# A change to a kernel

A Trainium2 kernel in raw Bass. Each change is traced through the code before it is run; then its result is given, and at the end why.

## The inputs

From the reference program:

~~~python
D_MODEL = 1024
BATCH = 1
SEQ = 256
DEPTH = 1
CONV_WIDTH = D_MODEL
CONV_K = 3
RWKV_HEAD = 64
RWKV_HEADS = D_MODEL // RWKV_HEAD
RWKV_WIDTH = RWKV_HEADS * RWKV_HEAD
DECAY_LORA = 64
AAA_LORA = 64
GATE_LORA = 160
N_EXPERTS = 32
TOP_K = 4
D_FF = D_MODEL
SWIGLU_ALPHA = 1.702
SWIGLU_LIMIT = 7.0
MOE_BLOCK = 256
NORM_EPS = 1e-5
GN_EPS = 64e-5
CONV_COLS = 3 * CONV_WIDTH
RWKV_COLS = 3 * RWKV_WIDTH + DECAY_LORA + AAA_LORA + GATE_LORA
GATE_COLS = 2 * D_MODEL
PROJ_COLS = CONV_COLS + RWKV_COLS + GATE_COLS
kernel_name = "hybrid_conv_rwkv7_moe_block"
_drawn_inputs = setup_inputs
def setup_inputs(seed: int = 0) -> dict:
    key = jax.random.key(seed)
    ks = jax.random.split(key, 24)
    L = DEPTH
    nrm = lambda k, shape, scale: jax.random.normal(k, shape, jnp.float32) * scale
    return {
        "x": nrm(ks[0], (BATCH, SEQ, D_MODEL), 1.0),
        "norm_mix_g": 1.0 + nrm(ks[1], (L, D_MODEL), 0.02),
        "w_in": nrm(ks[2], (L, D_MODEL, PROJ_COLS), D_MODEL ** -0.5),
        "conv_w": nrm(ks[3], (L, CONV_K, CONV_WIDTH), CONV_K ** -0.5),
        "shift_mu": jax.random.uniform(ks[4], (L, RWKV_COLS), jnp.float32),
        "decay_w0": jax.random.uniform(ks[5], (L, RWKV_WIDTH), jnp.float32, minval=-6.0, maxval=-1.0),
        "decay_w2": nrm(ks[6], (L, DECAY_LORA, RWKV_WIDTH), 0.1 * DECAY_LORA ** -0.5),
        "iclr_a0": nrm(ks[7], (L, RWKV_WIDTH), 0.5),
        "iclr_a2": nrm(ks[8], (L, AAA_LORA, RWKV_WIDTH), 0.1 * AAA_LORA ** -0.5),
        "gate_g2": nrm(ks[9], (L, GATE_LORA, RWKV_WIDTH), GATE_LORA ** -0.5),
        "k_k": 0.85 + nrm(ks[10], (L, RWKV_WIDTH), 0.02),
        "k_a": 1.0 + nrm(ks[11], (L, RWKV_WIDTH), 0.02),
        "r_k": nrm(ks[12], (L, RWKV_HEADS, RWKV_HEAD), 0.1),
        "ln_x_g": 1.0 + nrm(ks[13], (L, RWKV_WIDTH), 0.02),
        "ln_x_b": nrm(ks[14], (L, RWKV_WIDTH), 0.01),
        "w_out": nrm(ks[15], (L, D_MODEL, D_MODEL), D_MODEL ** -0.5),
        "norm_ffn_g": 1.0 + nrm(ks[16], (L, D_MODEL), 0.02),
        "router_w": nrm(ks[17], (L, D_MODEL, N_EXPERTS), D_MODEL ** -0.5),
        "router_b": nrm(ks[18], (L, N_EXPERTS), 0.01),
        "exp_w1": nrm(ks[19], (L, N_EXPERTS, D_MODEL, 2 * D_FF), D_MODEL ** -0.5),
        "exp_b1": nrm(ks[20], (L, N_EXPERTS, 2 * D_FF), 0.01),
        "exp_w2": nrm(ks[21], (L, N_EXPERTS, D_FF, D_MODEL), D_FF ** -0.5),
        "exp_b2": nrm(ks[22], (L, N_EXPERTS, D_MODEL), 0.01),
        "norm_final_g": 1.0 + nrm(ks[23], (D_MODEL,), 0.02),
    }
def setup_inputs(seed=0):
    import zlib
    import numpy as np
    out = dict(_drawn_inputs(seed))
    spreads = {}
    factors = {'decay_w2': 8.0,
     'k_k': 3.589,
     'k_a': 4.402,
     'ln_x_g': 3.316,
     'ln_x_b': 5.148,
     'exp_b1': 8.0,
     'exp_b2': 8.0,
     'norm_final_g': 2.9}
    for name, (base, spread) in spreads.items():
        noise = np.random.default_rng([zlib.crc32(name.encode()), seed]).standard_normal(out[name].shape)
        drawn = base * np.exp(spread * noise) if base else spread * noise
        out[name] = __import__('jax').numpy.asarray(drawn.astype(out[name].dtype))
    for name, factor in factors.items():
        out[name] = (out[name] * factor).astype(out[name].dtype)
    return out
~~~

## The kernel

This version passes the check below. Parts that the changes do not touch are left out, as marked.

~~~python
from contextlib import ExitStack
import numpy as np
import concourse.bass as bass
from concourse import mybir
ALU = mybir.AluOpType
ACT = mybir.ActivationFunctionType
F32 = mybir.dt.float32
BF16 = mybir.dt.bfloat16
I32 = mybir.dt.int32
U32 = mybir.dt.uint32
AX_X = mybir.AxisListType.X
P = 128
T = 256
D = 1024
TT = T // P
KT = D // P
HEAD = 64
E = 32
TOP = 4
CAP = 64
NORM_EPS, GN_EPS = 1e-5, 64e-5
ALPHA, LIMIT = 1.702, 7.0
KAPPA = float(np.exp(-0.5))
FAR = 1.0e4
COL_GB, COL_GC, COL_XIN = 0, D, 2 * D
COL_R, COL_K, COL_V = 3 * D, 4 * D, 5 * D
COL_LORA = 6 * D
LORA = 288
COL_GATE_CONV = COL_LORA + LORA
COL_GATE_RWKV = COL_GATE_CONV + D
CHUNK = 512
CONSTS = ["ident", "above", "above_eq", "below", "below16", "above16", "pair16", "pair32", "pair64",
          "head_ones", "ones", "slot", "expert", "pick"]
C_AT = {n: i * P for i, n in enumerate(CONSTS)}
PARAMS = [("norm_mix_g", 8), ("mu_r", 8), ("mu_k", 8), ("mu_v", 8), ("mu_lora", 3), ("w0", 8), ("a0", 8),
# ... lines 36 to 40 left out
NPAR = _n
def constants():
    p, f = np.arange(P)[:, None], np.arange(P)[None, :]
    pair = lambda b: (p // (2 * b) == f // (2 * b)) & (p // b % 2 == 0) & (f // b % 2 == 1)
    same16 = p // 16 == f // 16
    m = {
        "ident": p == f, "above": f > p, "above_eq": f >= p, "below": f < p,
        "below16": (f < p) & same16, "above16": (f > p) & same16,
        "pair16": pair(16), "pair32": pair(32), "pair64": pair(64),
        "head_ones": p // HEAD == f // HEAD, "ones": p == p + 0 * f,
        "slot": f % CAP + 0 * p, "expert": f % E + 0 * p, "pick": (p % E == f % E) & (p < 3 * E),
    }
    return np.concatenate([np.asarray(m[n], np.float32) for n in CONSTS], axis=1)
def build(nc, x, w_in, w_out, norm_ffn_g, norm_final_g, w2, a2, g2, router_w, router_b,
          exp_w1, exp_b1, exp_w2, exp_b2, params, consts, out):
    with ExitStack() as ctx:
        def sb(name, shape, dt=F32):
            return ctx.enter_context(nc.sbuf_tensor(name, shape, dt))
        def sem(name):
            return ctx.enter_context(nc.semaphore(name))
# ... lines 61 to 67 left out
        Y = SW
# ... lines 69 to 75 left out
        zb = sb("zb", [P, 2, 4 * HEAD])
# ... lines 77 to 81 left out
        C = lambda n, w=P: cst[:, C_AT[n]:C_AT[n] + w]
        pc = lambda n, m, h=P: par[0:h, P_AT[n] + m:P_AT[n] + m + 1]
        ps = [ctx.enter_context(nc.psum_tensor(f"ps{i}", [P, 512], F32)) for i in range(8)]
        ubuf = lambda i, half: flat(i)[:, 1024 * half:1024 * half + 1024].rearrange("p (l n) -> p l n", l=2)
        mL, mA, mAT, mAK = ubuf(i_XN, 0), ubuf(i_XN, 1), ubuf(i_CS, 0), ubuf(i_CS, 1)
        mRK, mRB, mP, mPT = ubuf(i_TMP, 0), ubuf(i_TMP, 1), ubuf(i_GC, 0), ubuf(i_GC, 1)
        mE = ubuf(i_GB, 0)
# ... lines 89 to 98 left out
        late_in = sem("late_in")
        gffn_in = sem("gffn_in")
        h3_cast = sem("h3_cast")
        h3_left = sem("h3_left")
        expert_in = [sem(f"expert_in{i}") for i in range(12)]
        merged = sem("merged")
        dve_chain = sem("dve_chain")
# ... lines 106 to 120 left out
        pe_l = [sem(f"pe_l{i}") for i in range(2)]
        dve_l = [sem(f"dve_l{i}") for i in range(2)]
        act_l = [sem(f"act_l{i}") for i in range(2)]
        z_done = [sem(f"z_done{i}") for i in range(2)]
        z_taken = [sem(f"z_taken{i}") for i in range(2)]
# ... lines 126 to 133 left out
        dve_h = sem("dve_h")
        act_h = sem("act_h")
        pe_h = sem("pe_h")
# ... lines 137 to 159 left out
        NIN = len(stream)
        stream += [(w_out, 0, CHUNK), (w_out, CHUNK, CHUNK)]
        def chunk(n):
            s = 2 * (n % 3)
            return ring[:, s:s + 2, :].rearrange("p s c -> p (s c)").rearrange("p (k c) -> p k c", k=KT)
        def chunk_in(n):
            return slot_in[2 * (n % 3)], 16 * (n // 3 + 1)
# ... lines 167 to 169 left out
        N_SHIFT = 27
        def blocks_until(n):
            last = max(i for i, blk in enumerate(blocks) if blk[0] == n)
            return last + 1 + (3 * KT if last >= N_SHIFT else 0)
        NPE, ND, NA = 18, 16, 8
        def flat_ring(i):
            return ring[:, i]
        def shifted(b):
            n, _, h = blocks[b]
            if b < 3:
                return CS[0:h, b, :]
            return (Kt, R, V)[(b - 3) // 8][:, (b - 3) % 8, :]
        SLOT = [2, 3, 11, 6, 7, 8, 9, 10, 0, 1, 4, 5]
        HB = flat(i_XN).rearrange("p (t d) -> p t d", t=TT)
        HN = flat(i_CS).rearrange("p (t d) -> p t d", t=TT)
        HNT = arr(flat(i_TMP))
        H3 = work[:, i_GC:i_GC + 2].rearrange("p a n -> p (a n)")[:, 0:3072].bitcast(BF16).rearrange(
            "p (t s d) -> p t s d", t=TT, s=3)
        h3tmp = (flat(i_GB)[:, 1024:2048], btok[:])
# ... lines 189 to 198 left out
        rw = late[:, 0:KT * E].rearrange("p (k e) -> p k e", k=KT)
        rb = late[:, 256:256 + E]
        lg = late[:, 320:320 + TT * E].rearrange("p (t e) -> p t e", t=TT)
# ... lines 202 to 204 left out
        ge = sb("ge", [P, TT, 8])
# ... lines 206 to 210 left out
        cnt = sb("cnt", [P, 8])
# ... lines 212 to 215 left out
        block = ctx.enter_context(nc.Block())
        @block.sync
        def _(sp):
            for t in range(TT):
                sp.dma_start(flat(i_G2)[:, t * D:(t + 1) * D], x[0, t * P:(t + 1) * P, :]).then_inc(x_in[t], 16)
            sp.dma_start(cst[:], consts).then_inc(const_in, 16)
            sp.dma_start(par[:], params).then_inc(const_in, 16)
            for n, (w, c0, width) in enumerate(stream):
                if n >= 3:
                    sp.wait_ge(blk_done, blocks_until(n - 3))
                s, _ = chunk_in(n)
                sp.dma_start(chunk(n)[:, :, 0:width],
                             w[0].rearrange("(k p) n -> p k n", p=P)[:, :, c0:c0 + width]).then_inc(s, 16)
                if n == 2:
                    sp.dma_start(flat(i_GB)[0:64, 0:D], w2[0]).then_inc(lora_in, 16)
                    sp.dma_start(flat(i_GB)[64:128, 0:D], a2[0]).then_inc(lora_in, 16)
                    sp.dma_start(flat(i_GB)[:, D:2 * D], g2[0, 0:P]).then_inc(lora_in, 16)
                    sp.dma_start(flat(i_XI)[0:32, 0:D], g2[0, P:P + 32]).then_inc(lora_in, 16)
            def load_expert(e, it):
                for j in range(12):
                    sp.wait_ge(w_used, it * 12 + j + 1)
                    if j < 8:
                        src = exp_w1[0, bass.ds(e, 1), j * P:(j + 1) * P, :].rearrange("a p n -> p (a n)")
                        dst = ring[:, SLOT[j], :]
                    else:
                        src = exp_w2[0, bass.ds(e, 1), (j - 8) * 2 * P:(j - 7) * 2 * P, :].rearrange(
                            "a (s p) n -> p (a s) n", p=P)
                        dst = ring[:, SLOT[j], :].rearrange("p (s n) -> p s n", s=2)
                    sp.dma_start(dst, src).then_inc(expert_in[j], 16)
            with sp.Fori(0, E) as e:
                load_expert(e, e)
            sp.wait_ge(rounds_in, 1)
            n_rounds = sp.value_load(rounds[0:1, 0:1], min_val=1, max_val=4)
            with sp.If(n_rounds > 1):
                with sp.Fori(1, n_rounds) as r:
                    with sp.Fori(0, E) as e:
                        load_expert(e, r * E + e)
            with sp.Else():
                sp.nop()
            for t in range(TT):
                sp.wait_ge(out_ready, t + 1)
                sp.dma_start(out[0, t * P:(t + 1) * P, :], HB[:, t, :]).then_inc(out_done, 16)
            sp.wait_ge(out_done, 16 * TT)
        @block.tensor
        def _(pe):
# ... lines 261 to 271 left out
            def bank_free(b):
                if b < 4:
                    pe.wait_ge(xn_ready, KT)
                elif b - 4 < N_SHIFT:
                    pe.wait_ge(blk_shifted, b - 3)
                else:
                    pe.wait_ge(blk_copied, b - 3 - N_SHIFT)
            def project(b, n, c0, width):
                bank_free(b)
                s, v = chunk_in(n)
                pe.wait_ge(s, v)
                for k in range(KT):
                    last = mm(ps[b % 4][0:width, 0:T], chunk(n)[:, k, c0:c0 + width], XN[:, k, :],
                              start=k == 0, stop=k == KT - 1)
                last.then_inc(blk_done, 1)
            def half_sums(src, banks):
                for i, b in enumerate(banks):
                    last = mm(ps[b][:, :], C("head_ones"), src[:, 512 * i:512 * i + 512], start=True, stop=True)
                last.then_inc(pe_sum, 1)
            def head_sums(src, banks):
                for i, b in enumerate(banks):
                    last = mm(ps[b][:, :], C("head_ones"), src[:, 512 * i:512 * i + 512], start=True, stop=True)
                last.then_inc(pe_sum, 1)
# ... lines 295 to 334 left out
            U4 = lambda t, i: t[:, i * P:(i + 1) * P]
            Q4 = lambda t, i: t[:, i * HEAD:(i + 1) * HEAD]
            tok = lambda c: slice(c * P, (c + 1) * P)
            def four(c, bank, lhs, rhs):
                for i in range(4):
                    last = mm(ps[4 * c + bank][:, i * P:(i + 1) * P], lhs(i), rhs(i), start=True, stop=True)
                return last
            def head(arr_, bt, c):
                rows, m0 = slice(64 * (bt % 2), 64 * (bt % 2) + 64), 4 * (bt // 2)
                return lambda i: arr_[rows, m0 + i, tok(c)]
            u = lambda arr_, c: (lambda i: U4(arr_[:, c, :], i))
            def first(bt, c):
                if bt:
                    pe.wait_ge(dve_l[c], bt * ND)
                    pe.wait_ge(act_l[c], bt * NA)
                four(c, 0, head(AA, bt, c), head(KK, bt, c))
                four(c, 1, head(KK, bt, c), head(AA, bt, c)).then_inc(pe_l[c], 1)
            def second(bt, c):
                if bt:
                    pe.wait_ge(y_taken[c], bt)
                    if not c:
                        pe.wait_ge(s_taken, bt)
                four(c, 2, head(Kt, bt, c), head(KK, bt, c))
                four(c, 3, head(Kt, bt, c), head(R, bt, c)).then_inc(pe_l[c], 1)
            for c in range(2):
                first(0, c)
            second(0, 0)
            for bt in range(4):
# ... lines 363 to 382 left out
                for c in range(2):
                    pe.wait_ge(act_l[c], bt * NA + 1)
                    pe.wait_ge(dve_l[c], bt * ND + 6)
                    four(c, 3, u(mP, c), u(mE, c)).then_inc(pe_l[c], 1)
                for c in range(2):
                    pe.wait_ge(act_l[c], bt * NA + 2)
                    four(c, 1, u(mPT, c), u(mP, c))
                    four(c, 2, u(mP, c), u(mPT, c)).then_inc(pe_l[c], 1)
                for c in range(2):
                    pe.wait_ge(act_l[c], bt * NA + 3)
                    pe.wait_ge(dve_l[c], bt * ND + 8)
                    four(c, 3, u(mA, c), u(mE, c)).then_inc(pe_l[c], 1)
                if bt == 2:
                    pe.wait_ge(y_centred, 1)
                    half_sums(yt, (0, 4))
                for c in range(2):
                    pe.wait_ge(act_l[c], bt * NA + 4)
                    four(c, 1, u(mAT, c), u(mA, c)).then_inc(pe_l[c], 1)
                for c in range(2):
                    pe.wait_ge(act_l[c], bt * NA + 5)
                    pe.wait_ge(dve_l[c], bt * ND + 9)
                    four(c, 3, u(mP, c), u(mE, c)).then_inc(pe_l[c], 1)
                if bt == 2:
                    pe.wait_ge(y_var, 1)
                for lv in range(3):
                    for c in range(2):
                        pe.wait_ge(dve_l[c], bt * ND + 10 + 2 * lv)
                        for i in range(4):
                            last = nc.tensor.transpose(U4(ps[4 * c], i), U4(mE[:, c, :], i), C("ident"))
                        last.then_inc(pe_l[c], 1)
                    for c in range(2):
                        four(c, 1, u(mL, c), u(mE, c)).then_inc(pe_l[c], 1)
                    for c in range(2):
                        pe.wait_ge(act_l[c], bt * NA + 6 + lv)
                        pe.wait_ge(dve_l[c], bt * ND + 11 + 2 * lv)
                        four(c, 2, u(mPT, c), u(mP, c)).then_inc(pe_l[c], 1)
                def product_z(c):
                    if c:
                        pe.wait_ge(s_taken, bt + 1)
                    for i in range(4):
                        z = Q4(ps[4 * c + 3], i)
                        last = mm(z, U4(mAK[:, c, :], i), vtok[:, c, hcol(i)], start=True, stop=not c)
                        if c:
                            last = mm(z, KK[rows, m0 + i, tok(1)], st[rows, m0 + i, :], start=False, stop=True)
                    last.then_inc(z_done[c], 1)
                def product_u(c):
                    pe.wait_ge(z_taken[c], bt + 1)
                    for i in range(4):
                        last = mm(Q4(ps[4 * c + 3], 4 + i), U4(mE[:, c, :], i), Q4(zb[:, c, :], i), start=True, stop=True)
                    last.then_inc(u_made[c], 1)
                def product_y(c):
                    pe.wait_ge(u_taken[c], bt + 1)
                    pe.wait_ge(dve_l[c], bt * ND + 16)
                    for i in range(4):
                        o = ps[4 * c + 2][rows, i * P:(i + 1) * P]
                        mm(o, Q4(ub[:, c, :], i), U4(mRB[:, c, :], i), start=True, stop=False)
                        last = mm(o, vtok[:, c, hcol(i)], U4(mRK[:, c, :], i), start=False, stop=not c)
                        if c:
                            last = mm(o, st[rows, m0 + i, :], R[rows, m0 + i, tok(1)], start=False, stop=True)
                    last.then_inc(y_made[c], 1)
                product_z(0)
                pe.wait_ge(dve_l[0], bt * ND + 16)
                product_u(0)
                if bt < 3:
# ... lines 447 to 455 left out
                if bt < 3:
                    first(bt + 1, 1)
                pe.wait_ge(dve_l[1], bt * ND + 16)
                product_u(1)
                if bt < 3:
# ... lines 461 to 465 left out
            half_sums(flat(i_SW)[:, 1024:2048], (4, 5))
            def out_product(t, half, k0):
                s, v = chunk_in(NIN + half)
                pe.wait_ge(s, v)
                for k in range(k0, k0 + 4):
                    last = mm(ps[2 * t + half][:, :], Y[:, k, t * P:(t + 1) * P], chunk(NIN + half)[:, k, :],
                              start=k == 0, stop=k == KT - 1)
                return last
# ... lines 474 to 484 left out
                    out_product(t, half, 4).then_inc(wout_done, 1)
            pe.wait_ge(wout_done, 2 * TT)
            pe.sem_inc(w_used, 4)
            for k0 in (0, 4):
                for t in range(TT):
                    pe.wait_ge(dve_h, 3 + t)
                    for k in range(k0, k0 + 4):
                        if k0 and not t:
                            pe.wait_ge(act_h, 2 + k - 3)
                        last = nc.tensor.transpose(ps[4 + k - k0][:, t * P:(t + 1) * P], HN[:, t, k * P:(k + 1) * P],
                                                   C("ident"))
                        if t:
                            last.then_inc(pe_h, 1)
            pe.wait_ge(act_h, 2 + KT)
            pe.wait_ge(late_in, 16 * 4)
            for t in range(TT):
                for k in range(KT):
                    last = mm(ps[6][:, t * E:(t + 1) * E], HNT[:, k, t * P:(t + 1) * P], rw[:, k, :],
                              start=k == 0, stop=k == KT - 1)
            last.then_inc(pe_h, 1)
            pe.wait_ge(dve_h, 6)
            mm(ps[7][:, 0:E], C("above"), msk[:, 0, :], start=True, stop=True)
            mm(ps[7][:, E:2 * E], C("ones"), msk[:, 0, :], start=True, stop=False)
            mm(ps[7][:, E:2 * E], C("above"), msk[:, 1, :], start=False, stop=True)
            mm(ps[7][:, 2 * E:3 * E], C("ones"), msk[:, 0, :], start=True, stop=False)
            mm(ps[7][:, 2 * E:3 * E], C("ones"), msk[:, 1, :], start=False, stop=True)
            pe.wait_ge(dve_h, 7)
            for t in range(TT):
                last = nc.tensor.transpose(ps[5][0:E, t * P:(t + 1) * P], gw[:, t, 0:E], C("ident"))
            last.then_inc(pe_h, 1)
            def gather():
                for k in range(KT):
                    for t in range(TT):
                        for s in range(3):
                            last = mm(ps[6][:, k * CAP:(k + 1) * CAP], H3[:, t, s, k * P:(k + 1) * P],
                                      sel[:, t, :], start=t + s == 0, stop=t + s == 3)
                last.then_inc(gathered, 1)
            def turn_gates():
                for t in range(TT):
                    last = nc.tensor.transpose(ps[7][:, t * P:(t + 1) * P], gsel[:, t, :], C("ident"))
                last.then_inc(gate_turned, 1)
# ... lines 526 to 555 left out
                        last = nc.tensor.transpose(ps[6][:, c * P:(c + 1) * P], actb[:, c * P:(c + 1) * P], C("ident"))
# ... lines 557 to 579 left out
        def _(act):
# ... lines 581 to 627 left out
            for n in range(8):
                dst = (vtok[:, 0], vtok[:, 1], btok[:], ktok[:])[n // 2][:, 512 * (n % 2):512 * (n % 2) + 512]
                act.wait_ge(pe_tok, n + 1)
                af(dst, ps[n][:, :], ACT.Copy).then_inc(act_tok, 1)
            def root(half):
                act.wait_ge(y_var, half + 1)
                af(yt, yt, ACT.Sqrt).then_inc(y_root, 1)
            act.wait_ge(dve_step, 6)
            for bt in range(4):
# ... lines 637 to 642 left out
                n_pe = lambda c, k: bt * NPE + k
                def take(c, k, dst, bank):
                    act.wait_ge(pe_l[c], n_pe(c, k))
                    af(dst[:, c, :], ps[4 * c + bank][:, :], ACT.Copy).then_inc(act_l[c], 1)
                for k, first, second in ((4, mP, mPT), (6, mA, mAT)):
                    for c in range(2):
                        take(c, k, first, 1)
                        take(c, k, second, 2)
                for c in range(2):
                    act.wait_ge(pe_l[c], n_pe(c, 7))
                    take(c, 8, mP, 1)
                for lv in range(3):
                    for c in range(2):
                        take(c, 10 + 3 * lv, mPT, 0)
                    if bt == 2 and lv == 0:
                        root(0)
                for c in range(2):
                    act.wait_ge(z_done[c], bt + 1)
                    af(zb[:, c, :], ps[4 * c + 3][:, 0:4 * HEAD], ACT.Copy).then_inc(z_taken[c], 1)
                    act.wait_ge(u_made[c], bt + 1)
                    af(ub[:, c, :], ps[4 * c + 3][:, 4 * HEAD:8 * HEAD], ACT.Copy).then_inc(u_taken[c], 1)
                    act.wait_ge(y_made[c], bt + 1)
                    af(Y[rows, m0:m0 + 4, c * P:(c + 1) * P],
                       ps[4 * c + 2][rows, :].rearrange("p (m t) -> p m t", m=4), ACT.Copy).then_inc(y_taken[c], 1)
            act.wait_ge(w_used, 8)
            for t in range(TT):
                act.dma_start(HB[:, t, :], x[0, t * P:(t + 1) * P, :]).then_inc(xres_in, 16)
            act.dma_start(rw, router_w[0].rearrange("(k p) e -> p k e", p=P)).then_inc(late_in, 16)
            act.dma_start(rb, router_b[0:1, :].partition_broadcast(P)).then_inc(late_in, 16)
            root(1)
            act.wait_ge(merged, 2)
            act.dma_start(gffn, norm_ffn_g[0:1, :].partition_broadcast(P)).then_inc(gffn_in, 16)
            act.dma_start(gfin, norm_final_g.partition_broadcast(P)).then_inc(late_in, 16)
            act.dma_start(b2s[0:E, :], exp_b2[0]).then_inc(late_in, 16)
            def root_of_squares(t, src, dst, ready, n, signal):
                act.wait_ge(ready, n)
                af(HN[:, t, :], HB[:, t, :], ACT.Square, accum_out=col[:, src + t:src + t + 1]).then_inc(act_chain, 1)
                squares[0] += 1
                act.wait_ge(act_chain, squares[0])
                af(col[:, dst + t:dst + t + 1], col[:, src + t:src + t + 1], ACT.Sqrt, scale=1.0 / D,
                   bias=col[:, 30:31]).then_inc(signal, 1)
            squares = [0]
            for t in range(TT):
                root_of_squares(t, 8, 12, dve_h, t + 1, act_h)
            def part(s_):
                for t in range(TT):
                    if s_ == 0:
                        act.wait_ge(dve_h, 3 + t)
                    else:
                        act.wait_ge(h3_left, 2 * (s_ - 1) + t + 1)
                    af(H3[:, t, s_, :], HN[:, t, :] if s_ == 0 else h3tmp[t], ACT.Copy).then_inc(h3_cast, 1)
            part(0)
            for k0 in (0, 4):
                for k in range(k0, k0 + 4):
                    act.wait_ge(pe_h, k + 1)
                    af(HNT[:, k, :], ps[4 + k - k0][:, 0:T], ACT.Copy).then_inc(act_h, 1)
                if k0 == 4:
                    part(1)
                    part(2)
            act.wait_ge(dve_h, 5)
            af(ge[:, :, 0:TOP], ge[:, :, 0:TOP], ACT.Exp).then_inc(act_h, 1)
            act.wait_ge(gathered, 1)
            af(xe, ps[6][:, :], ACT.Copy).then_inc(xe_ready, 1)
            act.wait_ge(rounds_in, 1)
            n_rounds = act.value_load(rounds[0:1, 0:1], min_val=1, max_val=4)
            with act.Fori(0, n_rounds) as r:
                with act.Fori(0, E) as e:
# ... lines 710 to 712 left out
                    act.wait_ge(act_turned, it + 1)
                    af(actT, ps[6][:, :], ACT.Copy).then_inc(at_ready, 1)
                    act.wait_ge(gathered, it + 2)
                    af(xe, ps[6][:, :], ACT.Copy).then_inc(xe_ready, 1)
            for t in range(TT):
                root_of_squares(t, 16, 20, dve_h, 8 + t, act_h)
        @block.vector
        def _(v):
            tt, ts, stt, cp = nc.vector.tensor_tensor, nc.vector.tensor_scalar, nc.vector.scalar_tensor_tensor, nc.vector.tensor_copy
            linked = [0]
            def link(ins):
                linked[0] += 1
                ins.then_inc(dve_chain, 1)
                v.wait_ge(dve_chain, linked[0])
            def per_feature(name, n=T):
                return par[:, P_AT[name]:P_AT[name] + KT].unsqueeze(2).to_broadcast([P, KT, n])
            def root_mean(src, dst, signal):
                ts(col[:, dst:dst + 2], col[:, src:src + 2], 1.0 / D, NORM_EPS, ALU.mult, ALU.add).then_inc(signal, 1)
            nc.vector.memset(col[:, 30:31], NORM_EPS)
            v.wait_ge(act_rms, 2)
# ... lines 733 to 806 left out
            def factors(step):
                if step == 0:
                    link(tt(G, G, G2, ALU.mult))
                if step == 1:
                    link(tt(BON, BON, per_feature("ln_b"), ALU.add))
                if step == 2:
                    link(tt(BON, BON, G, ALU.mult))
                if step == 3:
                    link(tt(BON, BON, XI, ALU.add))
                if step == 4:
                    link(tt(G, G, per_feature("ln_g"), ALU.mult))
                    v.sem_inc(factors_ready, 1)
# ... lines 819 to 833 left out
            def centre(half, banks):
                v.wait_ge(pe_sum, 3 + 2 * half)
                for i, b in enumerate(banks):
                    s_ = slice(512 * i, 512 * i + 512)
                    last = stt(ys(half)[:, s_], ps[b][:, :], -1.0 / HEAD, ys(half)[:, s_], ALU.mult, ALU.add)
                link(last)
                link(tt(yt, ys(half), ys(half), ALU.mult))
                v.sem_inc(y_centred, 1)
            def variance(half, banks):
                v.wait_ge(pe_sum, 4 + 2 * half)
                for i, b in enumerate(banks):
                    last = ts(yt[:, 512 * i:512 * i + 512], ps[b][:, :], 1.0 / HEAD, GN_EPS, ALU.mult, ALU.add)
                link(last)
                v.sem_inc(y_var, 1)
            def merge(half, step):
                cut = slice(1024 * half, 1024 * half + 1024)
                if step == 0:
                    v.wait_ge(y_root, half + 1)
                    link(nc.vector.reciprocal(yt, yt))
                if step == 1:
                    link(tt(ys(half), ys(half), yt, ALU.mult))
                if step == 2:
                    link(tt(ys(half), ys(half), flat(i_G)[:, cut], ALU.mult))
                if step == 3:
                    link(tt(ys(half), ys(half), flat(i_BON)[:, cut], ALU.add))
                    v.sem_inc(merged, 1)
            b4 = lambda t: t.rearrange("p (i n) -> p i n", i=4)
            mask = lambda n: C(n).unsqueeze(1).to_broadcast([P, 4, P])
            def mask_first(bt, c):
                v.wait_ge(pe_l[c], bt * NPE + 1)
                for dst, bank, name in ((mAT, 0, "above16"), (mA, 1, "below16"), (mL, 1, "below")):
                    tt(b4(dst[:, c, :]), b4(ps[4 * c + bank][:, :]), mask(name), ALU.mult).then_inc(dve_l[c], 1)
            def first_e(bt, c):
                if bt:
                    v.wait_ge(u_made[c], bt)
                v.wait_ge(dve_l[c], bt * ND + 1)
                tt(b4(mE[:, c, :]), b4(mAT[:, c, :]), mask("ident"), ALU.add).then_inc(dve_l[c], 1)
            def mask_second(bt, c):
                v.wait_ge(pe_l[c], bt * NPE + 2)
                if bt:
                    v.wait_ge(y_made[c], bt)
                tt(b4(mAK[:, c, :]), b4(ps[4 * c + 2][:, :]), mask("above"), ALU.mult).then_inc(dve_l[c], 1)
                tt(b4(mRK[:, c, :]), b4(ps[4 * c + 3][:, :]), mask("above_eq"), ALU.mult).then_inc(dve_l[c], 1)
# ... lines 877 to 880 left out
            for bt in range(4):
                q, m0 = bt % 2, 4 * (bt // 2)
                rows = slice(64 * q, 64 * q + 64)
                def at(c, k):
                    v.wait_ge(pe_l[c], bt * NPE + k)
                def done(c, ins):
                    ins.then_inc(dve_l[c], 1)
                def own(c, k):
                    v.wait_ge(dve_l[c], bt * ND + k)
# ... lines 890 to 909 left out
                for lv in range(3):
                    for c in range(2):
                        at(c, 11 + 3 * lv)
                        done(c, tt(b4(mP[:, c, :]), b4(ps[4 * c + 1][:, :]), mask(("pair16", "pair32", "pair64")[lv]), ALU.mult))
                    for c in range(2):
                        at(c, 12 + 3 * lv)
                        own(c, 10 + 2 * lv)
                        done(c, tt(mE[:, c, :], mE[:, c, :], ps[4 * c + 2][:, :], ALU.add))
                    if bt == 0 and lv < 2:
                        factors(3 + lv)
                    if bt == 1 and lv < 2:
# ... lines 921 to 924 left out
                tt(st[rows, m0:m0 + 4, :], ps[3][rows, 0:4 * HEAD].rearrange("p (m n) -> p m n", m=4),
                   dec[rows, m0:m0 + 4].unsqueeze(2).to_broadcast([64, 4, HEAD]), ALU.mult).then_inc(s_taken, 1)
                if bt < 3:
                    mask_first(bt + 1, 0)
# ... lines 929 to 936 left out
            for t in range(TT):
                v.wait_ge(wout_done, 2 * t + 2)
                v.wait_ge(xres_in, 16 * TT)
                for half in range(2):
                    s_ = slice(512 * half, 512 * half + 512)
                    last = tt(HB[:, t, s_], HB[:, t, s_], ps[2 * t + half][:, :], ALU.add)
                last.then_inc(dve_h, 1)
            v.wait_ge(gffn_in, 16)
            for t in range(TT):
                v.wait_ge(act_h, t + 1)
                link(nc.vector.reciprocal(col[:, 14 + t:15 + t], col[:, 12 + t:13 + t]))
                stt(HN[:, t, :], HB[:, t, :], col[:, 14 + t:15 + t], gffn, ALU.mult, ALU.mult).then_inc(dve_h, 1)
            v.wait_ge(dve_h, 4)
            for s_ in range(2):
                for t in range(TT):
                    v.wait_ge(h3_cast, 2 * s_ + t + 1)
                    link(tt(h3tmp[t], HN[:, t, :] if s_ == 0 else h3tmp[t], H3[:, t, s_, :], ALU.subtract))
                    v.sem_inc(h3_left, 1)
            v.wait_ge(pe_h, 9)
            link(tt(lg, ps[6][:, 0:TT * E].rearrange("p (t e) -> p t e", t=TT),
                    rb.unsqueeze(1).to_broadcast([P, TT, E]), ALU.add))
            for t in range(TT):
                link(nc.vector.max(mx[:, t, :], lg[:, t, :]))
                link(nc.vector.max_index(mi[:, t, :], mx[:, t, :], lg[:, t, :]))
            link(cp(mif[:], mi[:]))
            link(tt(ge[:, :, 0:TOP], mx[:, :, 0:TOP], mx[:, :, 0:1].to_broadcast([P, TT, TOP]), ALU.subtract))
            v.sem_inc(dve_h, 1)
            v.wait_ge(act_h, 3 + KT)
            link(nc.vector.tensor_reduce(cnt[:, 0:TT], ge[:, :, 0:TOP], AX_X, ALU.add))
            link(nc.vector.reciprocal(cnt[:, 2:2 + TT], cnt[:, 0:TT]))
            link(tt(ge[:, :, 0:TOP], ge[:, :, 0:TOP], cnt[:, 2:2 + TT].unsqueeze(2).to_broadcast([P, TT, TOP]), ALU.mult))
            for t in range(TT):
                link(tt(hot[:, t], C("expert", E).unsqueeze(2).to_broadcast([P, E, TOP]),
                        mif[:, t, 0:TOP].unsqueeze(1).to_broadcast([P, E, TOP]), ALU.is_equal))
            link(nc.vector.tensor_reduce(msk[:], hot, AX_X, ALU.add))
            v.sem_inc(dve_h, 1)
            for t in range(TT):
                link(tt(hot[:, t], hot[:, t], ge[:, t, 0:TOP].unsqueeze(1).to_broadcast([P, E, TOP]), ALU.mult))
            link(nc.vector.tensor_reduce(gw[:, :, 0:E], hot, AX_X, ALU.add))
            link(cp(gw[:, :, E:E + 1], gw[:, :, 0:1]))
            v.sem_inc(dve_h, 1)
            v.wait_ge(pe_h, 10)
            link(ts(rk[:, :, 0:E], msk[:], -FAR, FAR, ALU.mult, ALU.add))
            link(tt(rk[:, :, 0:E], rk[:, :, 0:E], ps[7][:, 0:2 * E].rearrange("p (t e) -> p t e", t=TT), ALU.add))
            link(ts(rk[:, :, E:E + 1], rk[:, :, 0:1], -float(CAP), None, ALU.add))
# ... lines 982 to 990 left out
            def select(e):
                tt(sel[:], C("slot", CAP).unsqueeze(1).to_broadcast([P, TT, CAP]),
                   rk[:, :, bass.ds(e, 1)].to_broadcast([P, TT, CAP]), ALU.is_equal).then_inc(sel_ready, 1)
                for t in range(TT):
                    ts(gsel[:, t, :], C("slot"), rk[:, t, bass.ds(e, 1)], gw[:, t, bass.ds(e, 1)],
                       ALU.is_equal, ALU.mult).then_inc(sel_ready, 1)
                ts(oh[:], C("ones", CAP)[0:3 * E], cst[0:3 * E, bass.ds(e + C_AT["pick"], 1)], None,
                   ALU.mult).then_inc(sel_ready, 1)
            select(0)
            with v.Fori(0, n_rounds) as r:
                with v.Fori(0, E) as e:
# ... lines 1002 to 1008 left out
                    v.wait_ge(glu_ready, it + 1)
                    stt(lin, lin, 1.0, glu, ALU.add, ALU.mult).then_inc(lin_ready, 1)
                    v.wait_ge(sig_ready, it + 1)
                    v.wait_ge(lin_ready, it + 1)
                    tt(actb, lin, sig, ALU.mult).then_inc(act_ready, 1)
                    select(e + 1)
                    v.wait_ge(w_used, it * 12 + 24)
                    cp(yb, ps[7][:, :]).then_inc(y_ready, 1)
                v.wait_ge(sel_ready, (r + 1) * (4 * E) + 4)
                ts(rk[:], rk[:], -float(CAP), None, ALU.add).then_inc(round_ready, 1)
                v.wait_ge(round_ready, r + 1)
            v.wait_ge(combined, n_rounds * E)
            for t in range(TT):
                for half in range(2):
                    s_ = slice(512 * half, 512 * half + 512)
                    last = tt(HB[:, t, s_], HB[:, t, s_], ps[2 * t + half][:, :], ALU.add)
                last.then_inc(dve_h, 1)
            for t in range(TT):
                v.wait_ge(act_h, 4 + KT + t)
                link(nc.vector.reciprocal(col[:, 22 + t:23 + t], col[:, 20 + t:21 + t]))
                stt(HB[:, t, :], HB[:, t, :], col[:, 22 + t:23 + t], gfin, ALU.mult, ALU.mult).then_inc(out_ready, 1)
_DIRECT = ["x", "w_in", "w_out", "norm_ffn_g", "norm_final_g", "decay_w2", "iclr_a2", "gate_g2", "router_w",
           "router_b", "exp_w1", "exp_b1", "exp_w2", "exp_b2"]
def kernel(**inputs):
# ... lines 1033 to 1044 left out
    args = [nc.dram_tensor(f"in_{n}", a.shape, mybir.dt.from_np(a.dtype), kind="ExternalInput").ap()
            for n, a in arrays.items()]
    args.append(nc.dram_tensor("out_0", (1, T, D), F32, kind="ExternalOutput").ap())
# ... lines 1048 to 1051 left out
~~~

## The check

Each version is built for the chip and then run in the instruction-level simulator with its race detector on. The run must end, and the outputs must be finite and agree with the reference within bounds. A version can fail by a data race, a semaphore race, a deadlock, NaN or inf, wrong values, a read of memory that it has not written, or a refusal by the build. The simulator fills memory that was never written with NaN and refuses most reads of bytes that still belong to an earlier tile. The race detector takes semaphore waits and drains, with what follows from them, as order. Queue order serves between TensorE's matmuls and transposes, except in the row-tile case below; on another engine it does not order a compute instruction's write after an earlier compute instruction's read, whatever the distance. It also counts as data races, when nothing orders them, two engines on one PSUM bank and 32-partition quadrant, reads included; two matmuls from different row tiles of one tiling mode into one bank and quadrant; and two Pool instructions in which different Q7 cores both read or both write the same 16 partitions, the cores being counted from each operand's start partition. A wait on an engine's compute instruction covers its earlier compute instructions. Most reads of SBUF or PSUM bytes last written under another tensor's name are refused, padding included.

## Change 1, to the kernel above

~~~diff
--- before.py
+++ after.py
@@ -29,7 +29,7 @@
 COL_GATE_CONV = COL_LORA + LORA
 COL_GATE_RWKV = COL_GATE_CONV + D
 CHUNK = 512
-CONSTS = ["ident", "above", "above_eq", "below", "below16", "above16", "pair16", "pair32", "pair64",
+CONSTS = ["ident", "above", "above_eq", "below", "below16", "above16", "pair16", "pair32",
           "head_ones", "ones", "slot", "expert", "pick"]
 C_AT = {n: i * P for i, n in enumerate(CONSTS)}
 PARAMS = [("norm_mix_g", 8), ("mu_r", 8), ("mu_k", 8), ("mu_v", 8), ("mu_lora", 3), ("w0", 8), ("a0", 8),
@@ -46,7 +46,7 @@
     m = {
         "ident": p == f, "above": f > p, "above_eq": f >= p, "below": f < p,
         "below16": (f < p) & same16, "above16": (f > p) & same16,
-        "pair16": pair(16), "pair32": pair(32), "pair64": pair(64),
+        "pair16": pair(16), "pair32": pair(32),
         "head_ones": p // HEAD == f // HEAD, "ones": p == p + 0 * f,
         "slot": f % CAP + 0 * p, "expert": f % E + 0 * p, "pick": (p % E == f % E) & (p < 3 * E),
     }
@@ -335,6 +335,7 @@
             U4 = lambda t, i: t[:, i * P:(i + 1) * P]
             Q4 = lambda t, i: t[:, i * HEAD:(i + 1) * HEAD]
             tok = lambda c: slice(c * P, (c + 1) * P)
+            small = lambda t, i: t[0:64, i * P:i * P + 64]
             def four(c, bank, lhs, rhs):
                 for i in range(4):
                     last = mm(ps[4 * c + bank][:, i * P:(i + 1) * P], lhs(i), rhs(i), start=True, stop=True)
@@ -404,18 +405,6 @@
                     four(c, 3, u(mP, c), u(mE, c)).then_inc(pe_l[c], 1)
                 if bt == 2:
                     pe.wait_ge(y_var, 1)
-                for lv in range(3):
-                    for c in range(2):
-                        pe.wait_ge(dve_l[c], bt * ND + 10 + 2 * lv)
-                        for i in range(4):
-                            last = nc.tensor.transpose(U4(ps[4 * c], i), U4(mE[:, c, :], i), C("ident"))
-                        last.then_inc(pe_l[c], 1)
-                    for c in range(2):
-                        four(c, 1, u(mL, c), u(mE, c)).then_inc(pe_l[c], 1)
-                    for c in range(2):
-                        pe.wait_ge(act_l[c], bt * NA + 6 + lv)
-                        pe.wait_ge(dve_l[c], bt * ND + 11 + 2 * lv)
-                        four(c, 2, u(mPT, c), u(mP, c)).then_inc(pe_l[c], 1)
                 def product_z(c):
                     if c:
                         pe.wait_ge(s_taken, bt + 1)
@@ -425,6 +414,35 @@
                         if c:
                             last = mm(z, KK[rows, m0 + i, tok(1)], st[rows, m0 + i, :], start=False, stop=True)
                     last.then_inc(z_done[c], 1)
+                for lv in range(3):
+                    for c in range(2):
+                        pe.wait_ge(dve_l[c], bt * ND + 10 + 2 * lv)
+                        for i in range(4):
+                            if lv < 2:
+                                last = nc.tensor.transpose(U4(ps[4 * c], i), U4(mE[:, c, :], i), C("ident"))
+                            else:
+                                last = nc.tensor.transpose(small(ps[4 * c], i), small(mE[:, c, :], i),
+                                                           C("ident", 64)[0:64])
+                        last.then_inc(pe_l[c], 1)
+                    for c in range(2):
+                        for i in range(4):
+                            if lv < 2:
+                                last = mm(U4(ps[4 * c + 1], i), U4(mL[:, c, :], i), U4(mE[:, c, :], i),
+                                          start=True, stop=True)
+                            else:
+                                last = mm(small(ps[4 * c + 1], i), mL[64:128, c, i * P:i * P + 64],
+                                          mE[64:128, c, i * P + 64:i * P + 128], start=True, stop=True)
+                        last.then_inc(pe_l[c], 1)
+                    if lv == 2:
+                        product_z(0)
+                    for c in range(2):
+                        pe.wait_ge(act_l[c], bt * NA + 6 + lv)
+                        pe.wait_ge(dve_l[c], bt * ND + 11 + 2 * lv)
+                        for i in range(4):
+                            cut = U4 if lv < 2 else small
+                            last = mm(cut(ps[4 * c + 2], i), cut(mPT[:, c, :], i), cut(mP[:, c, :], i),
+                                      start=True, stop=True)
+                        last.then_inc(pe_l[c], 1)
                 def product_u(c):
                     pe.wait_ge(z_taken[c], bt + 1)
                     for i in range(4):
@@ -440,7 +458,6 @@
                         if c:
                             last = mm(o, st[rows, m0 + i, :], R[rows, m0 + i, tok(1)], start=False, stop=True)
                     last.then_inc(y_made[c], 1)
-                product_z(0)
                 pe.wait_ge(dve_l[0], bt * ND + 16)
                 product_u(0)
                 if bt < 3:
@@ -485,23 +502,19 @@
                     out_product(t, half, 4).then_inc(wout_done, 1)
             pe.wait_ge(wout_done, 2 * TT)
             pe.sem_inc(w_used, 4)
-            for k0 in (0, 4):
-                for t in range(TT):
-                    pe.wait_ge(dve_h, 3 + t)
-                    for k in range(k0, k0 + 4):
-                        if k0 and not t:
-                            pe.wait_ge(act_h, 2 + k - 3)
-                        last = nc.tensor.transpose(ps[4 + k - k0][:, t * P:(t + 1) * P], HN[:, t, k * P:(k + 1) * P],
-                                                   C("ident"))
-                        if t:
-                            last.then_inc(pe_h, 1)
-            pe.wait_ge(act_h, 2 + KT)
-            pe.wait_ge(late_in, 16 * 4)
-            for t in range(TT):
+            for t in range(TT):
+                pe.wait_ge(dve_h, 3 + t)
                 for k in range(KT):
-                    last = mm(ps[6][:, t * E:(t + 1) * E], HNT[:, k, t * P:(t + 1) * P], rw[:, k, :],
+                    last = nc.tensor.transpose(ps[4 + 2 * t + k // 4][:, (k % 4) * P:(k % 4) * P + P],
+                                               HN[:, t, k * P:(k + 1) * P], C("ident"))
+                    if k % 4 == 3:
+                        last.then_inc(pe_h, 1)
+                pe.wait_ge(act_h, 2 + 2 * t + 2)
+                pe.wait_ge(late_in, 16 * 4)
+                for k in range(KT):
+                    last = mm(ps[0][:, t * E:(t + 1) * E], HNT[:, k, t * P:(t + 1) * P], rw[:, k, :],
                               start=k == 0, stop=k == KT - 1)
-            last.then_inc(pe_h, 1)
+                last.then_inc(pe_h, 1)
             pe.wait_ge(dve_h, 6)
             mm(ps[7][:, 0:E], C("above"), msk[:, 0, :], start=True, stop=True)
             mm(ps[7][:, E:2 * E], C("ones"), msk[:, 0, :], start=True, stop=False)
@@ -644,6 +657,9 @@
                 def take(c, k, dst, bank):
                     act.wait_ge(pe_l[c], n_pe(c, k))
                     af(dst[:, c, :], ps[4 * c + bank][:, :], ACT.Copy).then_inc(act_l[c], 1)
+                def take_z(c):
+                    act.wait_ge(z_done[c], bt + 1)
+                    af(zb[:, c, :], ps[4 * c + 3][:, 0:4 * HEAD], ACT.Copy).then_inc(z_taken[c], 1)
                 for k, first, second in ((4, mP, mPT), (6, mA, mAT)):
                     for c in range(2):
                         take(c, k, first, 1)
@@ -653,12 +669,19 @@
                     take(c, 8, mP, 1)
                 for lv in range(3):
                     for c in range(2):
-                        take(c, 10 + 3 * lv, mPT, 0)
+                        if lv < 2:
+                            take(c, 10 + 3 * lv, mPT, 0)
+                        else:
+                            act.wait_ge(pe_l[c], n_pe(c, 10 + 3 * lv))
+                            quarter = lambda t: t[0:64, :].rearrange("p (i n) -> p i n", i=4)[:, :, 0:64]
+                            af(quarter(mPT[:, c, :]), quarter(ps[4 * c]), ACT.Copy).then_inc(act_l[c], 1)
                     if bt == 2 and lv == 0:
                         root(0)
+                    if lv == 2:
+                        take_z(0)
                 for c in range(2):
-                    act.wait_ge(z_done[c], bt + 1)
-                    af(zb[:, c, :], ps[4 * c + 3][:, 0:4 * HEAD], ACT.Copy).then_inc(z_taken[c], 1)
+                    if c:
+                        take_z(1)
                     act.wait_ge(u_made[c], bt + 1)
                     af(ub[:, c, :], ps[4 * c + 3][:, 4 * HEAD:8 * HEAD], ACT.Copy).then_inc(u_taken[c], 1)
                     act.wait_ge(y_made[c], bt + 1)
@@ -684,23 +707,24 @@
             squares = [0]
             for t in range(TT):
                 root_of_squares(t, 8, 12, dve_h, t + 1, act_h)
-            def part(s_):
-                for t in range(TT):
-                    if s_ == 0:
-                        act.wait_ge(dve_h, 3 + t)
-                    else:
-                        act.wait_ge(h3_left, 2 * (s_ - 1) + t + 1)
-                    af(H3[:, t, s_, :], HN[:, t, :] if s_ == 0 else h3tmp[t], ACT.Copy).then_inc(h3_cast, 1)
-            part(0)
-            for k0 in (0, 4):
-                for k in range(k0, k0 + 4):
-                    act.wait_ge(pe_h, k + 1)
-                    af(HNT[:, k, :], ps[4 + k - k0][:, 0:T], ACT.Copy).then_inc(act_h, 1)
-                if k0 == 4:
-                    part(1)
-                    part(2)
+            def part(s_, t):
+                if s_ == 0:
+                    act.wait_ge(dve_h, 3 + t)
+                else:
+                    act.wait_ge(h3_left, 2 * (s_ - 1) + t + 1)
+                af(H3[:, t, s_, :], HN[:, t, :] if s_ == 0 else h3tmp[t], ACT.Copy).then_inc(h3_cast, 1)
+            for t in range(TT):
+                for half in range(2):
+                    act.wait_ge(pe_h, 3 * t + half + 1)
+                    af(HNT[:, 4 * half:4 * half + 4, t * P:(t + 1) * P],
+                       ps[4 + 2 * t + half][:, :].rearrange("p (k n) -> p k n", k=4), ACT.Copy).then_inc(act_h, 1)
+                part(0, t)
+            for t in range(TT):
+                part(1, t)
             act.wait_ge(dve_h, 5)
             af(ge[:, :, 0:TOP], ge[:, :, 0:TOP], ACT.Exp).then_inc(act_h, 1)
+            for t in range(TT):
+                part(2, t)
             act.wait_ge(gathered, 1)
             af(xe, ps[6][:, :], ACT.Copy).then_inc(xe_ready, 1)
             act.wait_ge(rounds_in, 1)
@@ -716,6 +740,13 @@
                     af(xe, ps[6][:, :], ACT.Copy).then_inc(xe_ready, 1)
             for t in range(TT):
                 root_of_squares(t, 16, 20, dve_h, 8 + t, act_h)
+        @block.gpsimd
+        def _(pool):
+            for s_ in range(2):
+                for t in range(TT):
+                    pool.wait_ge(h3_cast, 2 * s_ + t + 1)
+                    nc.gpsimd.tensor_tensor(h3tmp[t], HN[:, t, :] if s_ == 0 else h3tmp[t], H3[:, t, s_, :],
+                                            ALU.subtract).then_inc(h3_left, 1)
         @block.vector
         def _(v):
             tt, ts, stt, cp = nc.vector.tensor_tensor, nc.vector.tensor_scalar, nc.vector.scalar_tensor_tensor, nc.vector.tensor_copy
@@ -910,11 +941,17 @@
                 for lv in range(3):
                     for c in range(2):
                         at(c, 11 + 3 * lv)
-                        done(c, tt(b4(mP[:, c, :]), b4(ps[4 * c + 1][:, :]), mask(("pair16", "pair32", "pair64")[lv]), ALU.mult))
+                        if lv < 2:
+                            done(c, tt(b4(mP[:, c, :]), b4(ps[4 * c + 1][:, :]), mask(("pair16", "pair32")[lv]), ALU.mult))
+                        else:
+                            done(c, cp(b4(mP[0:64, c, :])[:, :, 0:64], b4(ps[4 * c + 1][0:64, :])[:, :, 0:64]))
                     for c in range(2):
                         at(c, 12 + 3 * lv)
                         own(c, 10 + 2 * lv)
-                        done(c, tt(mE[:, c, :], mE[:, c, :], ps[4 * c + 2][:, :], ALU.add))
+                        if lv < 2:
+                            done(c, tt(mE[:, c, :], mE[:, c, :], ps[4 * c + 2][:, :], ALU.add))
+                        else:
+                            done(c, cp(b4(mE[0:64, c, :])[:, :, 64:128], b4(ps[4 * c + 2][0:64, :])[:, :, 0:64]))
                     if bt == 0 and lv < 2:
                         factors(3 + lv)
                     if bt == 1 and lv < 2:
@@ -946,36 +983,29 @@
                 v.wait_ge(act_h, t + 1)
                 link(nc.vector.reciprocal(col[:, 14 + t:15 + t], col[:, 12 + t:13 + t]))
                 stt(HN[:, t, :], HB[:, t, :], col[:, 14 + t:15 + t], gffn, ALU.mult, ALU.mult).then_inc(dve_h, 1)
-            v.wait_ge(dve_h, 4)
-            for s_ in range(2):
-                for t in range(TT):
-                    v.wait_ge(h3_cast, 2 * s_ + t + 1)
-                    link(tt(h3tmp[t], HN[:, t, :] if s_ == 0 else h3tmp[t], H3[:, t, s_, :], ALU.subtract))
-                    v.sem_inc(h3_left, 1)
-            v.wait_ge(pe_h, 9)
-            link(tt(lg, ps[6][:, 0:TT * E].rearrange("p (t e) -> p t e", t=TT),
-                    rb.unsqueeze(1).to_broadcast([P, TT, E]), ALU.add))
-            for t in range(TT):
+            for t in range(TT):
+                v.wait_ge(pe_h, 3 + 3 * t)
+                link(tt(lg[:, t, :], ps[0][:, t * E:(t + 1) * E], rb, ALU.add))
                 link(nc.vector.max(mx[:, t, :], lg[:, t, :]))
                 link(nc.vector.max_index(mi[:, t, :], mx[:, t, :], lg[:, t, :]))
             link(cp(mif[:], mi[:]))
             link(tt(ge[:, :, 0:TOP], mx[:, :, 0:TOP], mx[:, :, 0:1].to_broadcast([P, TT, TOP]), ALU.subtract))
             v.sem_inc(dve_h, 1)
-            v.wait_ge(act_h, 3 + KT)
-            link(nc.vector.tensor_reduce(cnt[:, 0:TT], ge[:, :, 0:TOP], AX_X, ALU.add))
-            link(nc.vector.reciprocal(cnt[:, 2:2 + TT], cnt[:, 0:TT]))
-            link(tt(ge[:, :, 0:TOP], ge[:, :, 0:TOP], cnt[:, 2:2 + TT].unsqueeze(2).to_broadcast([P, TT, TOP]), ALU.mult))
             for t in range(TT):
                 link(tt(hot[:, t], C("expert", E).unsqueeze(2).to_broadcast([P, E, TOP]),
                         mif[:, t, 0:TOP].unsqueeze(1).to_broadcast([P, E, TOP]), ALU.is_equal))
             link(nc.vector.tensor_reduce(msk[:], hot, AX_X, ALU.add))
             v.sem_inc(dve_h, 1)
+            v.wait_ge(act_h, 7)
+            link(nc.vector.tensor_reduce(cnt[:, 0:TT], ge[:, :, 0:TOP], AX_X, ALU.add))
+            link(nc.vector.reciprocal(cnt[:, 2:2 + TT], cnt[:, 0:TT]))
+            link(tt(ge[:, :, 0:TOP], ge[:, :, 0:TOP], cnt[:, 2:2 + TT].unsqueeze(2).to_broadcast([P, TT, TOP]), ALU.mult))
             for t in range(TT):
                 link(tt(hot[:, t], hot[:, t], ge[:, t, 0:TOP].unsqueeze(1).to_broadcast([P, E, TOP]), ALU.mult))
             link(nc.vector.tensor_reduce(gw[:, :, 0:E], hot, AX_X, ALU.add))
             link(cp(gw[:, :, E:E + 1], gw[:, :, 0:1]))
             v.sem_inc(dve_h, 1)
-            v.wait_ge(pe_h, 10)
+            v.wait_ge(pe_h, 7)
             link(ts(rk[:, :, 0:E], msk[:], -FAR, FAR, ALU.mult, ALU.add))
             link(tt(rk[:, :, 0:E], rk[:, :, 0:E], ps[7][:, 0:2 * E].rearrange("p (t e) -> p t e", t=TT), ALU.add))
             link(ts(rk[:, :, E:E + 1], rk[:, :, 0:1], -float(CAP), None, ALU.add))
@@ -1024,7 +1054,7 @@
                     last = tt(HB[:, t, s_], HB[:, t, s_], ps[2 * t + half][:, :], ALU.add)
                 last.then_inc(dve_h, 1)
             for t in range(TT):
-                v.wait_ge(act_h, 4 + KT + t)
+                v.wait_ge(act_h, 8 + t)
                 link(nc.vector.reciprocal(col[:, 22 + t:23 + t], col[:, 20 + t:21 + t]))
                 stt(HB[:, t, :], HB[:, t, :], col[:, 22 + t:23 + t], gfin, ALU.mult, ALU.mult).then_inc(out_ready, 1)
 _DIRECT = ["x", "w_in", "w_out", "norm_ffn_g", "norm_final_g", "decay_w2", "iclr_a2", "gate_g2", "router_w",
~~~

### Trace

1. Hunks in order.
- `CONSTS`, `constants()`: `pair64` removed; later `C_AT` offsets move down 128.
- PE: `small` = partitions 0:64, 64 columns per block.
- PE: `lv` loop moved below `product_z`. At `lv == 2`: 64x64 transposes into `ps[4c]`, matmuls from `mL/mE[64:128]` into `ps[4c+1]`, `product_z(0)` (bank 3), small matmuls into `ps[4c+2]`.
- PE: the old `product_z(0)` call is removed.
- PE router: per `t`, transposes into `ps[4+2t+k//4]`, matmuls into `ps[0][:, t*E:(t+1)*E]`; `pe_h` and `act_h` recounted.
- ACT: `take_z`, quarter copy into `mPT`, `take_z(0)` earlier.
- ACT: `part(s_, t)`, `HNT` copies per `t`, `part(2)` after Exp.
- New Pool block: the `h3tmp` subtractions, with `h3_cast`, `h3_left`.
- DVE: copies into `mP` and `mE` at `lv == 2`.
- DVE: `lg` per `t` from `ps[0]`; softmax moved; waits `act_h` 7, `pe_h` 7, `act_h` 8+t.

2. Constants. Every printed use goes through `C` or `C_AT`, and no printed line still names `pair64`. The shape of `cst` is in lines left out.

3. Values at `lv == 2`. The old product is `mL^T mE` masked to p<64, f>=64. `mE` is block diagonal in 64-blocks after levels 16 and 32, so for f>=64 only rows 64:128 contribute. That equals `mL[64:128, 0:64]^T mE[64:128, 64:128]`, which now lands in columns 0:64 and is copied to `mP[0:64, 0:64]`. The old second product is `mE·mP`, nonzero only at rows 0:64, columns 64:128, where it equals `E00·mP`. The new `small(mPT)^T small(mP)` gives that block, since `mPT` holds `E00^T`. The old add went onto a zero block, so `cp` into `mE[0:64, :, 64:128]` is equal. All PSUM reads cover columns just written.

4. `pe_l`, `act_l`, `dve_l` still get one increment per group, so NPE=18, NA=8, ND=16 hold.

5. Row tiles at `lv == 2`. Transposes use rows 0:64 and write banks 0 and 4. The next matmuls use rows 64:128 and write banks 1 and 5. The last use rows 0:64 and write banks 2 and 6. Does any bank get two row tiles unordered?
- Bank 1 was written at `lv == 1` and read by DVE (`dve_l` 13); PE waits `dve_l[c] >= bt*16+14` first.
- `first(bt+1, c)` writes banks 0 and 1 from rows 0:64 or 64:128 after `dve_l[c] >= (bt+1)*16` and `act_l[c] >= (bt+1)*8`. These follow the DVE copy of bank 1 and the ACT copy of bank 0, each behind `pe_l`.
- `product_y` on bank 2 waits `dve_l` 16, which follows `pe_l` 18.
Each pair is ordered by a semaphore.

6. `product_z(0)` moved earlier. It writes `ps[3][:, 0:256]`. The last printed write of bank 3 is the matmul at `pe_l` 9; DVE's `dve_l` 10 must consume it (its line is left out), and PE has waited `dve_l[0] >= 14`. `mAK` is covered by the same wait. `take_z(0)` reads bank 3 behind `z_done[0]`; `product_u(0)` writes bank 3 only after `z_taken[0]`. `zb[:, 0]` was last read by the previous `product_u(0)`, covered by ACT's earlier `u_made[0]` wait. No cycle: `take_z(0)` follows the ACT takes at `pe_l` 16, and `product_z(0)` waits on nothing from ACT.

7. ACT's quarter write of `mPT` follows PE's `lv == 1` read, since `pe_l` 16 comes later in PE order. DVE's `mP` write waits `pe_l` 17; its `mE` write waits `pe_l` 18 and `own(c, 14)`.

8. Router counts. `pe_h`: t=0 gives 1, 2 (transposes), 3 (matmul); t=1 gives 4, 5, 6; the gate transposes give 7. ACT waits `3t+half+1` = 1, 2, 4, 5. DVE waits 3, 6, 7. `act_h`: roots 1, 2; copies 3, 4, 5, 6; Exp 7; final roots 8, 9. PE waits 4 and 6, DVE waits 7, 8, 9. All match. `dve_h` increments keep their order: 5, then 6 after `msk`, then 7.

9. Deadlock question. ACT `part(1, t)` waits `h3_left` 1, 2; Pool produces these after `h3_cast` 1, 2, which `part(0, t)` gives. `part(2, t)` waits 3, 4, after `h3_cast` 3, 4. Exp waits `dve_h` 5, which needs `pe_h` 6, which needs `act_h` 6, issued earlier on ACT. The chain ends.

10. Pool block. Operands are in SBUF, all 128 partitions from 0. The read of `HN[:, t]` follows `h3_cast`, which follows `dve_h >= 3+t`. The `s_=1` read of `h3tmp[0]` waits `h3_cast` 3, behind `h3_left` 1, the completion of the Pool write. Consecutive instructions on t=0 and t=1 touch different bytes, and core k serves the same partitions in both. Whether the builder takes the fp32/bf16 mix on Pool is not shown; the Trainium skill does not say.

11. Banks 4 to 7 for the transposes. The old code used the same four banks at this point. `ps[7]` is next written after `dve_h` 6, with ACT's copy covered by PE's `act_h >= 6` wait.

12. Bank 0, first write. `out_product` wrote `ps[0]` and DVE read it for `dve_h` 1. PE waits `dve_h >= 3` before t=0, so the router matmul follows that read.

13. Bank 0, t=0 read against t=1 write. DVE: `v.wait_ge(pe_h, 3)`, then `tt(lg[:, 0, :], ps[0][:, 0:32], rb, ...)`, all 128 partitions. PE at t=1 writes `ps[0][:, 32:64]`, all 128 partitions. Does any wait put the read before the write? PE's waits at t=1:
- `dve_h >= 4`: the `stt` for `HN[:, 1]`, which precedes the `lg` read in DVE's program, so it does not cover it.
- `act_h >= 6`: ACT's copy behind `pe_h` 5. ACT's earlier waits reach `dve_h >= 4`, through `pe_h`, and nothing later on DVE.
- `late_in >= 64`: DMAs.
The read signals only `dve_chain`, on which PE never waits. The next DVE signal that PE sees is `dve_h` 6, after these matmuls. In the other direction the read waits `pe_h` 3, and the t=1 group signals 6. The old `v.wait_ge(pe_h, 9)` came after both groups; that single wait is gone. The Trainium skill, "PSUM — Partial Sum Buffer", states that two engines on one bank and quadrant collide even at disjoint columns. The check counts this pairing as a data race. The two accesses are unordered on every schedule.

14. Remaining DVE moves. `hot` is read by the `msk` reduce and rewritten after `link` waits. `ge` is read after `act_h` 7. `rb` is covered through `pe_h` 3, behind `late_in`. The `ps[7]` read waits `pe_h` 7. `gather` reads `H3`; the waits in front of it are left out, and `part(2)` now comes after Exp, so DVE's `act_h` 7 no longer covers it. That is a possible second race, later in the run.

15. Weighing. Counts, values and the Pool ordering close. The bank 0 conflict of step 13 is certain from printed lines and comes before `gather`. A build refusal of the Pool instruction or the 64x64 transposes is possible but not shown. The version is expected to fail with a data race on `ps[0]`.

Verdict before the run: it fails with a data race (chance of passing: 4 in 100).

### Result

The version failed with a data race.

~~~text
PsumBankConflict: PSUM bank conflict (core 0): PE WRITE(ps0) and the earlier DVE READ(ps0) both use PSUM bank 0, partitions 0-31, and nothing orders them: the earlier instruction is DVE instruction #258 and engine PE is only synchronized with DVE instructions through #257.
Prior Instruction I-3665 : DVE TensorTensor wait:S[pe_h]>=3 out=[dt.float32@vtok_set+320:[[2048, 128], [1, 32]]] in=[dt.float32@ps0_set:[[512, 128], [1, 32]], dt.float32@vtok_set+256:[[2048, 128], [1, 32]]] op=AluOpType.add  update:S[dve_chain]++1
Current Instruction I-2339 :  PE Matmult wait:S[late_in]>=64 out=[dt.float32@ps0_set+32:[[512, 128], [1, 32]]] in=[dt.float32@vtok_set:[[2048, 128], [1, 32]], dt.float32@work_set+4224:[[20480, 128], [1, 128]]] start_tensor_calc=True stop_tensor_calc=False tile_size=(128, 128) tile_position=(0, 0) 
~~~

## Trying a fix

Step 13 found it: I-3665, DVE #258, reads ps0 columns 0:32 for t=0, while I-2339 writes ps0+32 for t=1, with PE synchronized only through #257. Separate banks remove the pairing. Step 14's H3 doubt likely needs PE to wait for all six `h3_cast` increments.

~~~diff
--- before.py
+++ after.py
@@ -513,5 +513,5 @@
                 pe.wait_ge(late_in, 16 * 4)
                 for k in range(KT):
-                    last = mm(ps[0][:, t * E:(t + 1) * E], HNT[:, k, t * P:(t + 1) * P], rw[:, k, :],
+                    last = mm(ps[t][:, t * E:(t + 1) * E], HNT[:, k, t * P:(t + 1) * P], rw[:, k, :],
                               start=k == 0, stop=k == KT - 1)
                 last.then_inc(pe_h, 1)
@@ -526,4 +526,5 @@
                 last = nc.tensor.transpose(ps[5][0:E, t * P:(t + 1) * P], gw[:, t, 0:E], C("ident"))
             last.then_inc(pe_h, 1)
+            pe.wait_ge(h3_cast, 3 * TT)
             def gather():
                 for k in range(KT):
@@ -986,5 +987,5 @@
             for t in range(TT):
                 v.wait_ge(pe_h, 3 + 3 * t)
-                link(tt(lg[:, t, :], ps[0][:, t * E:(t + 1) * E], rb, ALU.add))
+                link(tt(lg[:, t, :], ps[t][:, t * E:(t + 1) * E], rb, ALU.add))
                 link(nc.vector.max(mx[:, t, :], lg[:, t, :]))
                 link(nc.vector.max_index(mi[:, t, :], mx[:, t, :], lg[:, t, :]))
~~~

At t=1 PE writes bank 1, whose residual read precedes `dve_h` 1, so PE's `dve_h` wait covers it; the t=0 read keeps bank 0. `h3_cast` reaches 6 without needing anything after `pe_h` 6, so the new wait cannot close a cycle. The remaining risk is left-out buffers: `hot` is now written before `part(2)`, and a shared address with `h3tmp` would race. A pass is likely. Chance of passing: 77 in 100.

The patched version passed the check.

The run confirms that the split banks end the conflict; the patched version was not run on a chip. It cures the fault, gives up nothing of the change, and leaves the t=0 `lg` add unordered beside the t=1 matmuls. The `h3_cast` wait guesses at left-out lines, and no run tested it alone. The forecast's "without needing anything after `pe_h` 6" is false: `part(2)` follows Exp, whose `dve_h` 5 comes after DVE's `pe_h` 6 wait. No further PE work is needed, so no cycle.

## Why change 1 failed

The rule comes from the Trainium skill, "PSUM — Partial Sum Buffer": two engines on one bank and 32-partition quadrant at the same time collide even at disjoint columns. The original kernel also shared one bank, `ps[6]`, but `v.wait_ge(pe_h, 9)` put its single read after both groups.

A run on a chip would go wrong whenever the two accesses overlap in time, since that page reports `PSUM_COLLISION` and wrong read data (not run).

The trace in hindsight. Step 13 decided it, naming the pair, bank and columns that the message reports. Its counts recompute: `pe_h` 3 and 6, `act_h` 6, `late_in` 64.

The patched version leaves the Pool subtraction of step 10 and the 64x64 transposes of step 15 as the change wrote them, so its pass settles those doubts for the checker: both build and run.

The possible second race of step 14, `gather` against `part(2)`, is not settled. The patched version puts `pe.wait_ge(h3_cast, 3 * TT)` before `gather`, so its pass does not show whether the left-out lines already held that order.

Steps 2, 6 and 14 rested on left-out lines and said so.

To carry over. When one PSUM read after a whole loop of matmuls is split into a read per trip, check each read against the later trips' matmuls by bank and quadrant, not by column. Either a wait must order that read against those matmuls, before them or after them, or the two need different banks or different quadrants.
